# A change to a kernel

A Trainium2 kernel in raw Bass. Each change is traced through the code before it is run; then its result is given, and at the end why.

## The inputs

From the reference program:

~~~python
D_MODEL = 1024
BATCH = 1
SEQ = 512
DEPTH = 1
N_MEM = 256
XATTN_HEADS = 4
XATTN_HEAD_DIM = D_MODEL // XATTN_HEADS
D_FF = 2816
GLA_HEADS = 4
GLA_DK = 64
GLA_DV = 128
GLA_KEY_W = GLA_HEADS * GLA_DK
GLA_VAL_W = GLA_HEADS * GLA_DV
GATE_RANK = 16
GATE_TAU = 16.0
CHUNK = 64
CONV_W = 512
CONV_K = 3
D_MIX = GLA_VAL_W + CONV_W
EPS = 1e-6
IN_SPLITS = (GLA_KEY_W, GLA_KEY_W, GLA_VAL_W, GLA_VAL_W, GATE_RANK, GATE_RANK,
             CONV_W, CONV_W, CONV_W)
D_IN = sum(IN_SPLITS)
DEPTH_2 = 2
N_MIXERS = 2
N_META = 16
N_HEADS = 16
QK_NOPE_DIM = 64
QK_ROPE_DIM = 32
QK_HEAD_DIM = QK_NOPE_DIM + QK_ROPE_DIM
V_HEAD_DIM = 64
Q_LORA_RANK = 384
KV_LORA_RANK = 256
ROPE_THETA = 10000.0
Q_BLOCK = 128
POOL_WINDOWS = (2, 4, 8, 16)
N_POOL_GROUPS = len(POOL_WINDOWS)
POOL_GROUP_DIM = D_MODEL // N_POOL_GROUPS
CONV_WIDTH = 3
NORM_EPS = 1e-6
N_MLA_LAYERS = len(range(0, DEPTH_2, N_MIXERS))
N_POOL_LAYERS = DEPTH_2 - N_MLA_LAYERS
_drawn_inputs = setup_inputs
def setup_inputs(seed=0):
    out = dict(first_inputs(seed))
    for name, value in second_inputs(seed + 1).items():
        if name != "x":
            out[name + "_2"] = value
    return out
def setup_inputs(seed=0):
    import zlib
    import numpy as np
    out = dict(_drawn_inputs(seed))
    spreads = {}
    factors = {'ffn1_norm': 3.031,
     'gla_norm': 5.481,
     'conv_b': 3.444,
     'xattn_norm': 8.0,
     'mem_norm': 7.861,
     'ffn2_norm': 5.431,
     'ffn_conv_b_2': 5.291}
    for name, (base, spread) in spreads.items():
        noise = np.random.default_rng([zlib.crc32(name.encode()), seed]).standard_normal(out[name].shape)
        drawn = base * np.exp(spread * noise) if base else spread * noise
        out[name] = __import__('jax').numpy.asarray(drawn.astype(out[name].dtype))
    for name, factor in factors.items():
        out[name] = (out[name] * factor).astype(out[name].dtype)
    return out
~~~

## The kernel

This version passes the check below. Parts that the changes do not touch are left out, as marked.

~~~python
from contextlib import ExitStack
import numpy as np
import concourse.bass as bass
from concourse import mybir
F32 = mybir.dt.float32
F32R = mybir.dt.float32r
U32 = mybir.dt.uint32
ALU = mybir.AluOpType
ACT = mybir.ActivationFunctionType
AX = mybir.AxisListType
P = 128
D = 1024
KD = D // P
# ... lines 14 to 23 left out
GH, GDK, GDV, CHUNK = 4, 64, 128, 64
# ... lines 25 to 29 left out
RAW, SPLIT = 4, 2
SLOT = 8 * P
NEG = -float(2 ** 127)
C_ID, C_ONE, C_MF, C_MB, C_NEG, C_NEGM, C_DUP, C_ROPE, C_COR, C_RST = 0, 128, 256, 384, 512, 640, 656, 784, 1312, 1376
C_END = 1888
GROUP_ROWS = (
# ... lines 36 to 46 left out
def constant_tile():
# ... lines 48 to 51 left out
    c[:, C_ONE:C_ONE + P] = 1.0
# ... lines 53 to 65 left out
    for g, w in enumerate(WINDOWS):
# ... lines 67 to 70 left out
class Signal:
    def __init__(self, sem):
        self.sem = sem
        self.order = {}
        self.done = 0
    def declare(self, *keys):
        for k in keys:
            assert k not in self.order, k
            self.order[k] = len(self.order) + 1
    def at(self, key):
        return self.order[key]
    def inc(self, ins, key):
        self.done += 1
        assert self.order[key] == self.done, (key, self.done)
        ins.then_inc(self.sem, 1)
    def wait(self, eng, key):
        eng.wait_ge(self.sem, self.order[key])
class Unit:
    def __init__(self, kt, cols, src, form=None):
        self.kt, self.cols, self.src, self.form = kt, cols, src, form
        self.raw_cols = cols // P * (NOPE + ROPE) if form == "rotary" else cols
# ... lines 92 to 95 left out
def build(nc, A, out):
    ctx = ExitStack()
    with ctx:
        program(nc, ctx, A, out)
def program(nc, ctx, A, out):
    def sb(name, shape, dt=F32, scope=ctx):
        return scope.enter_context(nc.sbuf_tensor(name, shape, dt))
    def sem(name):
        return ctx.enter_context(nc.semaphore(name))
# ... lines 105 to 107 left out
    raw = sb("raw", [P, RAW, SLOT])
    w_hi = sb("w_hi", [P, SPLIT, SLOT], F32R)
    w_lo = sb("w_lo", [P, SPLIT, SLOT], F32R)
    const = sb("const", [P, C_END])
    cols = sb("cols", [P, len(GROUP_ROWS), P])
# ... lines 113 to 118 left out
    ident = const[:, C_ID:C_ID + P]
    ones = const[:, C_ONE:C_ONE + P]
    def column(name, index, tile, n=1):
        for g, group in enumerate(GROUP_ROWS):
            at = 0
            for nm, ix, rows in group:
                if nm == name and ix == index:
                    return cols[:, g, bass.ds(at + tile, n)] if not isinstance(tile, int) else cols[:, g, at + tile:at + tile + n]
                at += rows
        raise KeyError(name)
    start = ExitStack()
    rows = sb("rows", [P, len(GROUP_ROWS), P], scope=start)
    x_in = sb("x_in", [P, S1 // P, D], scope=start)
# ... lines 132 to 213 left out
    end = ExitStack()
    sb("M_place_end", [P, KD, S2], scope=end)
    out_tok = sb("out_tok", [P, S1 // P, D], scope=end)
    end.close()
    PS = [ctx.enter_context(nc.psum_tensor(f"PS{i}", [P, 2, 512], F32)) for i in range(4)]
    raw_loaded = [sem(f"raw_loaded{s}") for s in range(RAW)]
    hi_done = sem("hi_done")
    lo_done = sem("lo_done")
    unit_summed = sem("unit_summed")
    unit_read = sem("unit_read")
    x_hi = sem("x_hi")
    x_lo = sem("x_lo")
    sq_done = sem("sq_done")
    acc_done = sem("acc_done")
    norm_sum = sem("norm_sum")
    norm_ms = sem("norm_ms")
    norm_sd = sem("norm_sd")
    silu_done = sem("silu_done")
    hid_prod = sem("hid_prod")
    hid_hi = sem("hid_hi")
    hid_lo = sem("hid_lo")
    conv_tap = sem("conv_tap")
    conv_mid = sem("conv_mid")
    conv_done = sem("conv_done")
    post_scaled = sem("post_scaled")
# ... lines 239 to 244 stand in the diff
    out_done = sem("out_done")
    dve_step = sem("dve_step")
    act_step = sem("act_step")
    pool_step = sem("pool_step")
    pool_in = sem("pool_in")
    x_ready = Signal(sem("x_ready"))
    cols_ready = sem("cols_ready")
    turned = Signal(sem("turned"))
    pe_mix = Signal(sem("pe_mix"))
    act_mix = Signal(sem("act_mix"))
    dve_mix = Signal(sem("dve_mix"))
    pe_x = Signal(sem("pe_x"))
    act_x = Signal(sem("act_x"))
    dve_x = Signal(sem("dve_x"))
    pe_m = Signal(sem("pe_m"))
    job_summed = Signal(sem("job_summed"))
    job_read = Signal(sem("job_read"))
    act_m = Signal(sem("act_m"))
    dve_m = Signal(sem("dve_m"))
    out_ready = sem("out_ready")
    def tiled(w, kt, c0, width):
        return w[0:kt * P, c0:c0 + width].rearrange("(k p) m -> p k m", p=P)
    def by_tile(w, k0, kt):
        return w[k0 * P:(k0 + kt) * P, :].rearrange("(k p) (f m) -> p k f m", p=P, m=P)
    def ffn_units(wg, wu, wd, u_tile0):
        segs = []
        gv, uv = by_tile(wg, 0, KD), by_tile(wu, 0, KD)
        for f0, n in PARTS:
            body = []
            for a in range(2):
                body.append(Unit(KD, P, lambda i, f=f0 + a: gv[:, :, f + 2 * i, :]))
                body.append(Unit(KD, P, lambda i, f=f0 + a + u_tile0: uv[:, :, f + 2 * i, :]))
            segs.append(Loop(n // 2, body))
            dv = by_tile(wd, f0, n)
            segs.append(Loop(2, [Unit(n, P, lambda i, j=j, dv=dv: dv[:, :, j + 4 * i, :]) for j in range(4)]))
# ... lines 280 to 282 left out
    w_in, w_out = A["w_in"][0], A["w_out"][0]
# ... lines 284 to 293 left out
    w_kv, w_q, w_o = A["xattn_w_kv"][0], A["xattn_w_q"][0], A["xattn_w_o"][0]
# ... lines 295 to 300 left out
    w_dqkv, w_uq, w_ukv, w_mo = A["mla_w_dqkv_2"][0], A["mla_w_uq_2"][0], A["mla_w_ukv_2"][0], A["mla_w_o_2"][0]
# ... lines 302 to 310 left out
    w_pool = A["pool_w_group_2"][0]
    pool_units = [straight(w_pool[g].rearrange("(k p) m -> p k m", p=P), 2, 2 * P) for g in range(4)]
    w_cu, w_cd = A["ffn_w_up_2"], A["ffn_w_down_2"]
    SEGS = []
    PHASE = {}
    def phase(name, segs):
        PHASE[name] = sum(4 * s.count if isinstance(s, Loop) else 1 for s in SEGS)
        SEGS.extend(segs)
    phase("ffn1", ffn_units(A["ffn1_w_gate"][0], A["ffn1_w_up"][0], A["ffn1_w_down"][0], 0))
    phase("mix", mix_units)
    phase("xat", xat_units)
    phase("ffn2", ffn_units(A["ffn2_w_gate"][0], A["ffn2_w_up"][0], A["ffn2_w_down"][0], 0))
# ... lines 323 to 327 left out
    for s in SEGS:
# ... lines 329 to 331 left out
        else:
            FLAT.append(s)
    NUNITS = len(FLAT)
    def raw_view(n, u):
        return raw[:, n % RAW, 0:u.kt * u.raw_cols].rearrange("p (k m) -> p k m", k=u.kt)
    def hi_lo_pieces(n, u, dst):
        s, r = n % SPLIT, n % RAW
        if u.form == "kv":
            v = raw[:, r, 0:u.kt * u.cols].rearrange("p (g t m) -> p g t m", t=2, m=NOPE)
            half = u.kt * u.cols // 2
            cut = [slice(t * half, (t + 1) * half) for t in range(2)]
            return [(dst[:, s, c].rearrange("p (g m) -> p g m", m=NOPE), v[:, :, t, :],
                     w_hi[:, s, c].rearrange("p (g m) -> p g m", m=NOPE)) for t, c in enumerate(cut)]
        if u.form is None:
            w = u.kt * u.cols
            return [(dst[:, s, 0:w], raw[:, r, 0:w], w_hi[:, s, 0:w])]
        g = u.kt * u.cols // P
# ... lines 349 to 356 left out
    def sp_unit(sp, n, it, u):
        if n >= RAW or not (isinstance(it, int) and it == 0):
            sp.wait_ge(lo_done, later(n, it, 1 - RAW))
        sp.dma_start(raw_view(n, u), u.src(it)).then_inc(raw_loaded[n % RAW], 16)
    def walk(eng, step):
        n = 0
        for s in SEGS:
            if isinstance(s, Loop):
                for j, u in enumerate(s.units):
                    step(eng, n + j, 0, u)
                if s.count > 1:
                    with eng.Fori(1, s.count) as it:
                        for j, u in enumerate(s.units):
                            step(eng, n + j, it, u)
                n += 4 * s.count
            else:
                step(eng, n, 0, s)
                n += 1
            yield n
    def pool_unit(pool, n, it, u):
        pool.wait_ge(hi_done, later(n, it, 1))
        pieces = hi_lo_pieces(n, u, w_lo)
        for i, (d, r, h) in enumerate(pieces):
            ins = nc.gpsimd.tensor_tensor(d, r, h.bitcast(F32), ALU.subtract)
        ins.then_inc(lo_done, 1)
    def act_hi(act, n, it, u):
        act.wait_ge(raw_loaded[n % RAW], 16 * (n // RAW + 1) if isinstance(it, int) and it == 0
                    else 16 * it + 16 * (n // RAW + 1))
        if n >= SPLIT or not (isinstance(it, int) and it == 0):
            act.wait_ge(unit_summed, later(n, it, 1 - SPLIT))
        for d, r, _ in hi_lo_pieces(n, u, w_hi):
# ... lines 388 to 394 left out
    def psv(pair, blk):
        return PS[pair][:, 0, :] if blk == 1 else PS[pair][:, :, 0:CW]
# ... lines 397 to 408 left out
    def pe_unit(pe, n, it, u, ahi, alo, outs, ready=None, cols0=0, signal=True, wait=True):
# ... lines 410 to 414 left out
        for k in range(u.kt):
            if ready:
                ready(k)
            c0 = k * u.cols + cols0
# ... lines 419 to 427 left out
    def outs_of(pair, blk):
        return [(PS[pair][:, c, 0:w], c0, w) for c, c0, w in chunks(blk)]
    def pe_norm(pe, s, pair, blk, source=acc, need=None):
        if need is None:
            pe.wait_ge(acc_done, KD * s + KD)
        for ps, c, w in outs_of(pair, blk):
            ins = nc.tensor.matmul(ps, ones, source[:, c:c + w], start=True, stop=True)
        return ins
    def pe_square(pe, s, pair, blk, k):
        pe.wait_ge(sq_done, KD * s + k + 1)
        for ps, c, w in outs_of(pair, blk):
            ins = nc.tensor.matmul(ps, ones, sq[:, k % 2, c:c + w], start=(k == 0), stop=(k == KD - 1))
        ins.then_inc(acc_done, 1)
    def pe_first_unit(pe, n, s, d, blk, free):
        pair = (n + 3) % 4
        if free:
            pe.wait_ge(unit_read, free)
        def ready(k):
            if k:
                pe_square(pe, s, pair, blk, k - 1)
            pe.wait_ge(x_lo, KD * d + k + 1)
        pe_unit(pe, n, 0, FLAT[n], lambda k: hi(k, blk), lambda k: lo(k, blk), outs_of(n % 4, blk), ready)
        pe_square(pe, s, pair, blk, KD - 1)
    def step_link(eng, sm):
        n = [0]
        def link(ins):
            n[0] += 1
            ins.then_inc(sm, 1)
            eng.wait_ge(sm, n[0])
        return link
    block = ctx.enter_context(nc.Block())
# ... lines 459 to 465 stand in the diff
        if count > 2:
            with act.Fori(1, count - 1) as it:
                body(it)
        if count > 1:
            body(count - 1)
    def run_loop(eng, count, body):
        body(0)
        if count > 1:
            with eng.Fori(1, count) as it:
                body(it)
    def static(it):
        return isinstance(it, int)
    def first(it):
        return isinstance(it, int) and it == 0
    def act_split(act, d, m, j, blk, gain):
        nc.scalar.activation(hi(m, blk), xt(m, blk), ACT.Identity, scale=gain(m)).then_inc(x_hi, 1)
    def act_square(act, s, m, j, src, w):
        if not (static(m) and KD * s + m < 2):
            act.wait_ge(acc_done, m + (KD * s - 1))
        nc.scalar.activation(sq[:, j % 2, 0:w], src, ACT.Square).then_inc(sq_done, 1)
    def dve_split(dve, d, m, blk, gain):
        dve.wait_ge(x_hi, m + (KD * d + 1))
        nc.vector.scalar_tensor_tensor(lo(m, blk), xt(m, blk), gain(m), hi(m, blk).bitcast(F32), ALU.mult,
                                       ALU.subtract).then_inc(x_lo, 1)
    def dve_acc(dve, s, m, j, w):
        dve.wait_ge(sq_done, m + (KD * s + 1))
        if static(m) and m == 0:
# ... lines 493 to 503 left out
        act.wait_ge(act_step, act_steps[0])
    def act_rsqrt(act, dst, v):
        act_link(act, nc.scalar.activation(dst, v, ACT.Ln))
        return nc.scalar.activation(dst, dst, ACT.Exp, scale=-0.5)
    def newton(link, r, v, t, s, last=None):
        link(nc.vector.tensor_tensor(t, s, s, ALU.mult))
        link(nc.vector.scalar_tensor_tensor(t, t, -0.5, v, ALU.mult, ALU.mult))
        (last or link)(nc.vector.scalar_tensor_tensor(r, t, 1.5, s, ALU.add, ALU.mult))
    def dve_norm(dve, link, s, pair, blk, rc=0):
        w = width(blk)
        if s in PE_SUMMED:
            dve.wait_ge(acc_done, KD * (s + 1))
        else:
            dve.wait_ge(norm_sum, len([x for x in range(s + 1) if x not in PE_SUMMED]))
        if rc:
            link(nc.vector.tensor_scalar(ms[:, w:w + rc], PS[pair][:, 1, 0:rc], 1.0 / D, EPS, ALU.mult, ALU.add))
        nc.vector.tensor_scalar(sv(ms[:, 0:w], blk), psv(pair, blk), 1.0 / D, EPS, ALU.mult, ALU.add).then_inc(norm_ms, 1)
        dve.wait_ge(norm_sd, s + 1)
        w += rc
        newton(link, rn[:, 0:w], ms[:, 0:w], rt[:, 0:w], sd[:, 0:w])
    def gain_of(name, index):
        return lambda m: column(name, index, m)
    G_FFN1, G_MIX, G_XAT = gain_of("ffn1_norm", 0), gain_of("mix_norm", 0), gain_of("xattn_norm", 0)
    G_MEM, G_FFN2, G_FIN = gain_of("mem_norm", 0), gain_of("ffn2_norm", 0), gain_of("final_norm", None)
    G_PRE = [gain_of("norm_mix_pre_2", i) for i in range(2)]
    G_POST = [gain_of("norm_mix_post_2", i) for i in range(2)]
# ... lines 530 to 558 stand in the diff
                                      ident[0:META, 0:META])
# ... lines 560 to 581 stand in the diff
        for k in range(KD):
            turned.wait(dve, ("x", k))
            x_ready.inc(nc.vector.tensor_copy(xt(k, 1), PS[(k + 2) % 4][:, 0, :]), ("x", k))
            if k:
                dve_split(dve, D_FFN1, k - 1, 1, G_FFN1)
                dve_acc(dve, S_FFN1, k - 1, k - 1, S1)
        dve_split(dve, D_FFN1, KD - 1, 1, G_FFN1)
        dve_acc(dve, S_FFN1, KD - 1, KD - 1, S1)
    def pe_ffn(pe, name, blk, inv, s, d):
        n = PHASE[name]
        n0 = n
        for pi, (f0, nt) in enumerate(PARTS):
            def up(it, n=n, pi=pi):
                for j in range(4):
                    begin = first(it) and pi == 0
                    if begin and j == 0 and s in PE_SUMMED:
                        pe_first_unit(pe, n, s, d, blk, n)
                        continue
                    ready = None
                    if begin and j == 0:
                        ready = lambda k: pe.wait_ge(x_lo, KD * d + k + 1)
                    if begin and j == 3:
                        pe.wait_ge(norm_ms, s + 1)
                    pe_unit(pe, n + j, it, FLAT[n + j], lambda k: hi(k, blk), lambda k: lo(k, blk),
                            outs_of((n + j) % 4, blk), ready)
                    if begin and j == 0:
# ... lines 608 to 613 stand in the diff
                for j in range(4):
                    ready = None
                    if first(it) and j == 0:
                        ready = lambda k: pe.wait_ge(hid_lo, inv * FT + f0 + k + 1)
                    pe_unit(pe, n + j, it, FLAT[n + j], lambda k: h_hi[:, k, 0:width(blk)],
                            lambda k: h_lo[:, k, 0:width(blk)], outs_of((n + j) % 4, blk), ready)
            run_loop(pe, 2, down)
            n += KD
    def act_ffn(act, name, blk, inv, s, after):
        n = PHASE[name]
        w = width(blk)
        cb = (inv - 2) * FT
        for pi, (f0, nt) in enumerate(PARTS):
            count = nt // 2
            def look(it, n, j, count):
                if static(it):
                    if n + j + 2 + 4 * it < NUNITS:
                        act_hi(act, n + j + 2, it, FLAT[n + j + 2 + 4 * it])
                else:
                    act_hi(act, n + j + 2, it, FLAT[n + (j + 2) % 4])
            def up(it, n=n, pi=pi, f0=f0, count=count):
                for a in range(2):
                    g = (inv * FT + f0 + a) + 2 * it
                    look(it, n, 2 * a, count)
                    if first(it) and pi == 0 and a == 0:
                        act_sqrt(act, s, w)
# ... lines 640 to 657 left out
            def down(it, n=n, pi=pi):
                for j in range(4):
                    look(it, n, j, 2)
                    if pi == len(PARTS) - 1:
# ... lines 662 to 670 left out
    def dve_ffn(dve, link, name, blk, inv, s, after):
# ... lines 672 to 680 left out
        for pi, (f0, nt) in enumerate(PARTS):
            def up(it, n=n, f0=f0):
                for a in range(2):
                    g = (inv * FT + f0 + a) + 2 * it
                    f = (f0 + a) + 2 * it
                    for b, (buf, cv_) in enumerate(((g_buf, g_conv), (u_buf, u_conv))):
                        m = n + 2 * a + b
                        dst = buf[:, 2:2 + w] if blk == 2 else buf[:, 0:w]
                        dve.wait_ge(unit_summed, later(m, it, 1))
                        nc.vector.tensor_tensor(sv(dst, blk), psv(m % 4, blk), r, ALU.mult).then_inc(unit_read, 1)
                        if blk == 2:
                            ci = (2 * (cb + f0 + a) + b + 1) + 4 * it
                            ft = f + FT if b else f
                            dve.wait_ge(conv_tap, ci)
                            nc.vector.scalar_tensor_tensor(cv_[:, :], buf[:, 1:1 + w], tap(inv - 2, 1, ft), cv_[:, :],
                                                           ALU.mult, ALU.add).then_inc(conv_mid, 1)
                            dve.wait_ge(conv_mid, ci)
                            nc.vector.scalar_tensor_tensor(cv_[:, :], buf[:, 0:w], tap(inv - 2, 0, ft), cv_[:, :],
                                                           ALU.mult, ALU.add).then_inc(conv_done, 1)
                    up_src = u_conv if blk == 2 else u_buf
                    if blk == 2:
                        dve.wait_ge(conv_done, (2 * (cb + f0 + a) + 2) + 4 * it)
                    else:
                        dve.wait_ge(unit_read, later(n, it, 2 * a + 2))
                    dve.wait_ge(silu_done, g + 1)
                    nc.vector.tensor_tensor(hid[:, 0:w], g_act[:, 0:w], up_src[:, 0:w], ALU.mult).then_inc(hid_prod, 1)
# ... lines 707 to 712 stand in the diff
                for j in range(4):
                    m = j + 4 * it
                    dve.wait_ge(unit_summed, later(n, it, j + 1))
                    ps = psv((n + j) % 4, blk)
                    if pi:
                        dve.wait_ge(unit_read, later(n_down, it, j + 1))
                    if blk == 1:
                        nc.vector.scalar_tensor_tensor(xt(m, 1), ps, 0.5, xt(m, 1), ALU.mult, ALU.add).then_inc(unit_read, 1)
                    elif pi == 0:
                        nc.vector.tensor_copy(sv(M[:, m, :], 2), ps).then_inc(unit_read, 1)
                    else:
                        nc.vector.tensor_tensor(sv(M[:, m, :], 2), ps, sv(M[:, m, :], 2), ALU.add).then_inc(unit_read, 1)
                    if pi == len(PARTS) - 1:
                        after(m, j)
            run_loop(dve, 2, down)
            n_down = n
            n += KD
    def pe_post(pe, s, n):
        pe.wait_ge(unit_read, n)
        pe_norm(pe, s, n % 4, 2).then_inc(norm_sum, 1)
    def dve_post(dve, link, i, s, n, gain, d_next=None, g_next=None):
        dve_norm(dve, link, s, n % 4, 2)
        for k in range(KD + 2):
            if k < KD:
                if k >= 3:
                    dve.wait_ge(post_added, KD * i + k - 2)
                nc.vector.scalar_tensor_tensor(post_t[:, k % 3, 0:S2], M[:, k, :], gain(k), rn[:, 0:S2], ALU.mult,
# ... lines 740 to 753 left out
    def pe_out(pe):
        pe.wait_ge(post_added, 4 * KD)
        for t in range(S1 // P):
            for k in range(KD):
                ins = nc.tensor.transpose(PS[t][:, k // 4, (k % 4) * P:(k % 4 + 1) * P],
                                          X[:, k, META + t * P:META + (t + 1) * P], ident)
            turned.inc(ins, ("out", t))
    def dve_out(dve):
        for t in range(S1 // P):
            turned.wait(dve, ("out", t))
            nc.vector.tensor_copy(out_tok[:, t, :].rearrange("p (c w) -> p c w", c=2), PS[t][:, :, :]).then_inc(out_ready, 1)
    pe_mix.declare("lg", *[("kt", i) for i in range(4)], *[("ds", i) for i in range(4)],
                   ("att", 0), ("att", 1), ("o", 0), ("att", 2), ("o", 1), ("att", 3),
                   ("osum", 0), ("o", 2), ("osum", 1), ("o", 3), ("osum", 2), ("osum", 3))
    act_mix.declare("abs", "exp", "ln", "eq", "es", "ek", *[("r", j) for j in range(4)], *[("ktc", i) for i in range(4)],
                    *[("tap", j) for j in range(4)],
                    ("osq", 0), ("osq", 1), ("osd", 0), ("osq", 2), ("osd", 1), ("osq", 3), ("osd", 2), ("osd", 3))
    dve_mix.declare("gz", *[("min", i) for i in range(4)], "scan", "diff", ("qin", 0), ("qin", 1), ("kst", 0), ("kst", 1),
# ... lines 772 to 779 left out
    def side_of(c):
        at = c // 2
        return SIDE[2 * (c % 2) + at // 2][:, at % 2 * 256:(at % 2 + 1) * 256]
    def pe_mixer(pe):
# ... lines 784 to 823 left out
        for i in range(4):
            for t in range(4):
                ins = nc.tensor.transpose(SIDE[i][:, t * P:(t + 1) * P], t3[:, i, t * P:(t + 1) * P], ident)
# ... lines 827 to 887 left out
        for j in range(KD):
# ... lines 889 to 891 left out
            pe_unit_order(pe, m, H, L, 1, lambda at: pe.wait_ge(x_lo, KD * D_MIXO + at + 1) if j == 0 else None)
    def pe_unit_order(pe, n, ahi, alo, blk, ready):
# ... lines 894 to 897 left out
        for at, k in enumerate(MIXO_ORDER):
            ready(at)
            wh, wl = w_hi[:, s, k * P:(k + 1) * P], w_lo[:, s, k * P:(k + 1) * P]
            for ps, c, w in outs_of(n % 4, blk):
                nc.tensor.matmul(ps, wh, ahi(k)[:, c:c + w], start=(at == 0), stop=False)
                nc.tensor.matmul(ps, wh, alo(k)[:, c:c + w], start=False, stop=False)
                ins = nc.tensor.matmul(ps, wl, ahi(k)[:, c:c + w], start=False, stop=(at == u.kt - 1))
        ins.then_inc(unit_summed, 1)
    osq = [o_sq[:, h % 2, :] for h in range(4)]
    def act_mixer(act):
# ... lines 908 to 910 left out
        act.dma_start(gate_w[0:16, 0:256], A["gate_fwd_w"][0]).then_inc(small_in, 16)
        act.dma_start(gate_w[16:32, 256:512], A["gate_bwd_w"][0]).then_inc(small_in, 16)
# ... lines 913 to 978 left out
        act.dma_start(mem_in[:, :, :], A["mem"][0].rearrange("(t p) d -> p t d", p=P)).then_inc(x_loaded, 16)
# ... lines 980 to 990 left out
    def act_split_all(act, d, gain, n):
        act.wait_ge(unit_summed, n)
        for m in range(KD):
            act_split(act, d, m, m, 1, gain)
    def dve_split_all(dve, d, gain):
        for m in range(KD):
            dve_split(dve, d, m, 1, gain)
    def dve_mixer(dve, link):
# ... lines 999 to 1021 left out
        reset = const[:, C_RST:C_RST + S1]
# ... lines 1023 to 1055 left out
        def states(i):
            pe_mix.wait(dve, ("ds", i))
            order = range(0, NCH - 1) if i < 2 else range(NCH - 1, 0, -1)
            step = 1 if i < 2 else -1
            for at, c in enumerate(order):
                for a in range(2):
                    p0 = GDK * a
                    ds = side_of(c)[p0:p0 + GDK, a * GDV:(a + 1) * GDV]
                    to = state[p0:p0 + GDK, i, c + step, :]
                    if at == 0:
                        ins = nc.vector.tensor_copy(to, ds)
                    else:
                        ins = nc.vector.scalar_tensor_tensor(to, state[p0:p0 + GDK, i, c, :], dec[p0:p0 + GDK, i, c:c + 1], ds,
                                                             ALU.mult, ALU.add)
                    if at == NCH - 2 and a == 1:
# ... lines 1071 to 1103 left out
        def masked(h):
# ... lines 1105 to 1107 left out
            for d in range(2):
                mask = const[:, (C_MF, C_MB)[d]:(C_MF, C_MB)[d] + P].bitcast(U32)
# ... lines 1110 to 1140 left out
    pe_x.declare(*[("mt", k) for k in range(KD)], "msum", ("s", 0), ("s", 1),
                 *[x for i in range(16) for x in (([("s", i + 2)] if i < 14 else []) + [("t", i)]
                                                  + ([("pv", i // 4 - 1)] if i % 4 == 0 and i else []))], ("pv", 3))
    act_x.declare(*[(a, k) for k in range(KD) for a in ("mhi", "msq")], "msd", ("p", 0), ("p", 1),
                  *[x for i in range(16) for x in ((("tc", i),) if i >= 14 else (("tc", i), ("p", i + 2)))])
    dve_x.declare(*[(a, k) for k in range(KD) for a in ("mlo", "macc")], "mms", "mrn", ("max", 0),
# ... lines 1147 to 1149 left out
    def pe_xat(pe):
# ... lines 1151 to 1154 left out
        for k in range(KD):
# ... lines 1156 to 1158 left out
            for t in range(2):
                ins = nc.tensor.transpose(SIDE[k % 4][:, t * P:(t + 1) * P], mem_in[:, t, k * P:(k + 1) * P], ident)
# ... lines 1161 to 1204 left out
        def turn(i):
# ... lines 1206 to 1208 left out
            for mt in range(2):
                ins = nc.tensor.transpose(XT[:, mt * P:(mt + 1) * P], xp[:, i % 3, mt * P:(mt + 1) * P], ident)
# ... lines 1211 to 1341 left out
    def act_fin(act):
        act_sqrt(act, S_FIN, S1)
        for k in range(KD):
            x_ready.wait(act, ("fin", k))
            act_split(act, D_MLA, k, k, 2, G_PRE[0])
            act_square(act, S_MLA, k, k, X[:, k, :], S2)
    def dve_fin(dve, link):
        dve_norm(dve, link, S_FIN, (PHASE["ffn2"] + 68) % 4, 1)
        for k in range(KD + 1):
            if k < KD:
                x_ready.inc(nc.vector.scalar_tensor_tensor(xt(k, 1), xt(k, 1), G_FIN(k), rn[:, 0:S1], ALU.mult, ALU.mult),
                            ("fin", k))
            if k:
                dve_split(dve, D_MLA, k - 1, 2, G_PRE[0])
    ITEMS = (4, 2, 1, 3, 0)
    KEYS = {j: META + P * j for j in range(5)}
    QROW = {j: max(META + P * (j - 1), 0) for j in range(5)}
    TOK0 = {j: max(META + P * (j - 1), 0) for j in range(5)}
    OFF = {}
    for j in ITEMS:
        OFF[j] = sum(KEYS[i] for i in ITEMS[:ITEMS.index(j)])
    WIDE = PS[0][:, :, :].rearrange("p b c -> p (b c)")
    PLACE = {4: WIDE[:, 0:528], 2: WIDE[:, 528:800], 1: WIDE[:, 800:944], 3: PS[1][:, 0, 0:400], 0: PS[1][:, 0, 400:416]}
    GROUPS = ((4, 2, 1), (3, 0))
    SEQ = [(h, j) for h in range(MH) for j in ITEMS]
    NI = len(ITEMS)
    def group_of(j):
        return [g for g in GROUPS if j in g][0]
    class Job:
        def __init__(self, unit, kind, at, last):
            self.unit, self.kind, self.at, self.last = unit, kind, at, last
    def kv_jobs(t):
        at = [("k", (a, c)) for a in range(2) for c in range(2)] + [("v", (0, 1)), ("v", (2, 3)), ("v", (4,))]
        return [Job(3 * t, kind, (t,) + x if kind == "k" else (t, x), i == len(at) - 1) for i, (kind, x) in enumerate(at)]
# ... lines 1376 to 1385 stand in the diff
    job_read.declare(*[(j.kind, j.at) for j in JOBS if not j.last])
    JOB_BANKS = [PS[1][:, 1, :], PS[2][:, 0, :], PS[2][:, 1, :], PS[3][:, 0, :], PS[3][:, 1, :], PS[0][:, 0, :], PS[0][:, 1, :],
                 PS[1][:, 0, :]]
    def job_bank(job):
        at = JOBS.index(job)
        return JOB_BANKS[at % len(JOB_BANKS)] if at < len(FIRST_JOBS) else JOB_BANKS[0]
    def job_wait(eng, job, n, signal, unit_signal):
        if job.last:
            eng.wait_ge(unit_signal, n + job.unit + 1)
        else:
            signal.wait(eng, (job.kind, job.at))
    def pe_mla_order():
        o = [("s", 0, j) for j in ITEMS]
        for x, (h, j) in enumerate(SEQ):
            o.append(("t", h, j))
            if h + 1 < MH and j == 1:
                o += [("s", h + 1, i) for i in GROUPS[0]]
            if h + 1 < MH and j == 0:
                o += [("s", h + 1, i) for i in GROUPS[1]]
            if x:
                o.append(("pv",) + SEQ[x - 1])
        return o + [("pv",) + SEQ[-1]]
    PROBS_AT = {4: (), 2: ((0, 3), (0, 0)), 1: (), 3: ((1, 4),), 0: ((1, 2), (1, 1))}
    def act_mla_order():
        o = [("p", 0, j) for j in GROUPS[0]]
        for x, (h, j) in enumerate(SEQ):
# ... lines 1412 to 1422 left out
    def dve_mla_order():
        o = [("max", 0, j) for j in GROUPS[0]]
        for x, (h, j) in enumerate(SEQ):
            o.append(("pn", h, j))
# ... lines 1427 to 1430 left out
    pe_m.declare("sums", "dup", *pe_mla_order())
    act_m.declare(*[(a, t) for t in range(5) for a in ("chi", "csq")], "qsd", "kvsd", "krope", *act_mla_order())
    dve_m.declare(*[(a, t) for t in range(5) for a in ("clo", "cacc")], "kr", "qms", "kvms", "krope", "ct", "rkv", "masks",
# ... lines 1434 to 1442 left out
    def pe_mla(pe):
# ... lines 1444 to 1452 left out
        for pair, src in ((0, acc), (1, r_kv)):
            for ps, c, w in outs_of(pair, 2):
# ... lines 1455 to 1459 left out
        for ps, c, w in outs_of(3, 2):
            ins = nc.tensor.matmul(ps, const[NOPE:, C_DUP:C_DUP + P], q4[NOPE:, 1, c:c + w], start=True, stop=True)
# ... lines 1462 to 1464 left out
        for job in FIRST_JOBS:
            pe_job(pe, n, job)
# ... lines 1467 to 1469 left out
        for x, (h, j) in enumerate(SEQ):
# ... lines 1471 to 1486 left out
    def pe_job(pe, n, job):
        at = JOBS.index(job)
        before = at - (len(JOB_BANKS) if at < len(FIRST_JOBS) else 1)
        if before >= 0:
            job_wait(pe, JOBS[before], n, job_read, unit_read)
        m = n + job.unit
        pe.wait_ge(lo_done, m + 1)
        s, bank = m % SPLIT, job_bank(job)
        if job.kind == "v":
            for i, j in enumerate(job.at[1]):
# ... lines 1497 to 1501 left out
        else:
            _, a, c = job.at
            x_hi_, x_lo_, kt = (cq_hi, cq_lo, 3) if job.kind == "q" else (ckv_hi, ckv_lo, 2)
# ... lines 1505 to 1509 left out
        if job.last:
            ins.then_inc(unit_summed, 1)
        else:
            job_summed.inc(ins, (job.kind, job.at))
# ... lines 1514 to 1527 left out
        else:
            nc.tensor.matmul(dst, q, k, start=True, stop=False)
            w = min(P, KEYS[j])
            ins = nc.tensor.matmul(dst[:, KEYS[j] - w:], m0, m1[:, 0:w], start=False, stop=True)
        pe_m.inc(ins, ("s", h, j))
    def pe_turn(pe, x):
        h, j = SEQ[x]
        dve_m.wait(pe, ("pn", h, j))
        if x:
            act_m.wait(pe, ("tc",) + SEQ[x - 1])
        for i in range(1, j + 1):
            k0 = OFF[j] + TOK0[i]
            nc.tensor.transpose(PS[2][:, 0, (i - 1) * P:i * P], pr[:, h % 2, k0:k0 + P], ident)
        pe_m.inc(nc.tensor.transpose(PS[2][0:META, 1, 0:P], pr[:, h % 2, OFF[j]:OFF[j] + META], ident), ("t", h, j))
    def pe_values(pe, x):
        h, j = SEQ[x]
        if j == ITEMS[0] and h >= 2:
            dve_m.wait(pe, ("ol", h - 2, 1))
        act_m.wait(pe, ("tc", h, j))
        p0 = VD * (h % 2)
        nq = META if j == 0 else P
        dst = PS[3][p0:p0 + VD, 1, 0:P] if j == 4 else PS[3][p0:p0 + VD, 0, TOK0[j]:TOK0[j] + nq]
        for i in range(j + 1):
            kk = META if i == 0 else P
            ins = nc.tensor.matmul(dst, v4[0:kk, h // 4 % 2, i, h % 4 * VD:(h % 4 + 1) * VD], pt[0:kk, x % 2, i, 0:nq],
                                   start=(i == 0), stop=(i == j))
# ... lines 1554 to 1560 stand in the diff
        act_sqrt(act, S_MLA, S2)
        for t in range(5):
            hi_to(act, n + t + 2)
            act.wait_ge(unit_read, n + t + 1)
            h, _, g, _, _ = latent(t)
            act_m.inc(nc.scalar.activation(h, cq[:, t % 3, :], ACT.Identity, scale=g), ("chi", t))
            if t >= 2:
                dve_m.wait(act, ("cacc", t - 2))
            act_m.inc(nc.scalar.activation(sq[:, t % 2, 0:S2], cq[:, t % 3, :], ACT.Square), ("csq", t))
        hi_to(act, n + 7)
        dve_m.wait(act, "qms")
        act_m.inc(act_rsqrt(act, sd[:, 0:S2], ms[:, 0:S2]), "qsd")
        dve_m.wait(act, "kvms")
        act_m.inc(act_rsqrt(act, kv_sd, kv_ms), "kvsd")
        n += 6
        hi_to(act, n + 1)
        dve_m.wait(act, "krope")
        for i in range(4, 8):
            ins = nc.scalar.activation(two(k8[NOPE:, i, :]), PS[3][NOPE:, :, 0:CW], ACT.Copy)
        act_m.inc(ins, "krope")
        hi_to(act, n + 3)
        def probs(h, j):
            dve_m.wait(act, ("max", h, group_of(j)[-1]))
            if h >= 2:
                pe_m.wait(act, ("t", h - 2, j))
            act_m.inc(nc.scalar.activation(prob(h, j), PLACE[j], ACT.Exp, bias=mst[:, h, j, 0:1], accum_out=mst[:, h, j, 1:2]),
# ... lines 1587 to 1606 left out
        for x, (h, j) in enumerate(SEQ):
            t, i = x // (4 * NI), x % (4 * NI)
            if i in HI_AT:
                hi_to(act, n + min(3 * t + HI_AT[i], 3 * MH // 4 + 1))
# ... lines 1611 to 1622 left out
    def dve_mla(dve, link):
# ... lines 1624 to 1626 left out
        for t in range(5):
# ... lines 1628 to 1631 left out
            h, l, g, a, at = latent(t)
# ... lines 1633 to 1635 left out
            if at == 0:
# ... lines 1637 to 1641 left out
        rope = const[:, C_ROPE:C_ROPE + S2]
# ... lines 1643 to 1662 left out
        link(nc.vector.tensor_copy(mask_r[:, 0, :], ident))
        dve_m.inc(nc.vector.tensor_copy(mask_r[:, 1, :], const[:, C_NEG:C_NEG + P]), "masks")
        n += 6
        for job in FIRST_JOBS:
            dve_job(dve, n, job)
# ... lines 1668 to 1674 left out
        def lower(h):
            p0 = VD * (h % 2)
            for i, (c0, c1, src) in enumerate(((0, 400, PS[3][p0:p0 + VD, 0, 0:400]), (400, S2, PS[3][p0:p0 + VD, 1, 0:P]))):
# ... lines 1678 to 1682 left out
        for x, (h, j) in enumerate(SEQ):
# ... lines 1684 to 1696 left out
    def dve_job(dve, n, job):
        job_wait(dve, job, n, job_summed, unit_summed)
        bank, r = job_bank(job), []
        if job.kind == "q":
            p, a, c = job.at
            cols_ = slice(c * CW, (c + 1) * CW)
            r.append(nc.vector.tensor_tensor(q4[:, (2 * p + a) % 4, cols_], bank[:, 0:CW], ct[:, cols_], ALU.mult))
        elif job.kind == "k":
            t, a, c = job.at
            cols_ = slice(c * CW, (c + 1) * CW)
            for i in range(2):
                p0 = NOPE * i
                r.append(nc.vector.tensor_tensor(k8[0:NOPE, (4 * t + 2 * a + i) % 8, cols_], bank[p0:p0 + NOPE, 0:CW],
                                                 r_kv[p0:p0 + NOPE, cols_], ALU.mult))
        else:
            t, tiles = job.at
            for i, j in enumerate(tiles):
                rows_ = META if j == 0 else P
                r.append(nc.vector.tensor_scalar(v4[0:rows_, t % 2, j, :], bank[0:rows_, i * 256:(i + 1) * 256],
                                                 r_kv[0:rows_, S2 + j:S2 + j + 1], None, ALU.mult))
        if job.last:
            r[-1].then_inc(unit_read, 1)
        else:
            job_read.inc(r[-1], (job.kind, job.at))
    pool_mixed = Signal(sem("pool_mixed"))
    pool_evac = Signal(sem("pool_evac"))
    pool_mixed.declare(*range(4))
    pool_evac.declare(*range(0, KD, 2))
# ... lines 1725 to 1773 left out
    def window_sums(add, a, dst, win):
        src, span, turn = a, 1, 0
        while span < win:
            to, lo_ = dst[turn], 2 * span - 1
            add(to[:, :, lo_:], src[:, :, lo_:], src[:, :, lo_ - span:S2 + 16 - span])
            src, span, turn = to, 2 * span, 1 - turn
# ... lines 1780 to 1782 left out
    def pool_windows(pool):
        pool.wait_ge(pool_in, 1)
        steps = [0]
        def add(to, a, b):
# ... lines 1787 to 1789 left out
            nc.gpsimd.tensor_tensor(to, a, b, ALU.add).then_inc(pool_step, 1)
        window_sums(add, group_in(3), (pd[:, 0, :, :], pd[:, 1, :, :]), WINDOWS[3])
    def dve_pool(dve, link):
# ... lines 1793 to 1802 left out
                if mt:
                    ins.then_inc(unit_read, 1)
                else:
                    pool_evac.inc(ins, m)
        link(normed(6))
        normed(7).then_inc(pool_in, 1)
        for g, win in enumerate(WINDOWS):
            if g < 3:
                link(normed(2 * g))
                link(normed(2 * g + 1))
                src = window_sums(lambda to, a, b: link(nc.vector.tensor_tensor(to, a, b, ALU.add)), group_in(g), (pb, pc), win)
            else:
                dve.wait_ge(pool_step, 4)
                src = pd[:, 1, :, :]
            cor = const[:, C_COR + 16 * g:C_COR + 16 * (g + 1)]
            for k in range(2):
                link(nc.vector.tensor_tensor(src[:, k, 16:32], src[:, k, 16:32], cor, ALU.mult))
            pool_mixed.inc(nc.vector.scalar_tensor_tensor(mixed[:, 2 * g:2 * g + 2, :], src[:, :, 16:], 1.0 / win,
                                                          group_in(g)[:, :, 16:], ALU.mult, ALU.subtract), g)
            pool_mixed.wait(dve, g)
            for k in (2 * g, 2 * g + 1):
                dve.wait_ge(x_hi, KD * D_POOL + k + 1)
                nc.vector.tensor_tensor(lo(k, 2), mixed[:, k, :], hi(k, 2).bitcast(F32), ALU.subtract).then_inc(x_lo, 1)
            if g:
                evacuate(g - 1)
# ... lines 1828 to 1837 stand in the diff
            sp.dma_start(out[0, t * P:(t + 1) * P, :], out_tok[:, t, :]).then_inc(out_done, 16)
        sp.wait_ge(out_done, 16 * (S1 // P))
    @block.gpsimd
    def _(pool):
        after = {PHASE[name] + 1: i for i, name in enumerate(("cffn0", "pool", "cffn1"))}
        def step(pool, n, it, u):
            pool_unit(pool, n, it, u)
            if static(it) and n in after:
                pool_post(pool, after[n])
                if n == PHASE["pool"] + 1:
                    pool_windows(pool)
        for _ in walk(pool, step):
            pass
        pool_post(pool, 3)
    @block.scalar
    def _(act):
        act_start(act)
        act_ffn(act, "ffn1", 1, 0, S_FFN1, lambda m, j: (act_split(act, D_MIX, m, j, 1, G_MIX),
                                                         act_square(act, S_MIX, m, j, xt(m, 1), S1)))
        act_mixer(act)
        act_xat(act)
        act_ffn(act, "ffn2", 1, 1, S_FFN2, lambda m, j: act_square(act, S_FIN, m, j, xt(m, 1), S1))
        act_fin(act)
        act_mla(act)
        act_post(act, 0, S_MLAP, S_CF0, D_CF0, G_FPRE[0])
        act_ffn(act, "cffn0", 2, 2, S_CF0, lambda m, j: act_square(act, S_CF0P, m, j, M[:, m, :], S2))
# ... lines 1864 to 1870 left out
    def _(pe):
# ... lines 1872 to 1886 left out
    def _(dve):
        link = step_link(dve, dve_step)
        dve_start(dve)
# ... lines 1890 to 1910 left out
def kernel(**inputs):
# ... lines 1912 to 1915 left out
    for name in INPUTS + ("const",):
        a = constant_tile() if name == "const" else np.ascontiguousarray(inputs[name])
# ... lines 1918 to 1923 left out
~~~

## The check

Each version is built for the chip and then run in the instruction-level simulator with its race detector on. The run must end, and the outputs must be finite and agree with the reference within bounds. A version can fail by a data race, a semaphore race, a deadlock, NaN or inf, wrong values, a read of memory that it has not written, or a refusal by the build. The simulator fills memory that was never written with NaN and refuses most reads of bytes that still belong to an earlier tile.

## Change 1, to the kernel above

~~~diff
--- before.py
+++ after.py
@@ -239,6 +239,7 @@
     post_added = sem("post_added")
     const_in = sem("const_in")
     rows_in = sem("rows_in")
+    gain_in = sem("gain_in")
     x_loaded = sem("x_loaded")
     meta_loaded = sem("meta_loaded")
     small_in = sem("small_in")
@@ -459,7 +460,7 @@
     S_FFN1, S_MIX, S_XAT, S_FFN2, S_FIN, S_MLA, S_MLAP, S_CF0, S_CF0P, S_POOL, S_POOLP, S_CF1, S_CF1P = range(13)
     PE_SUMMED = (S_MLA, S_CF0, S_POOL, S_POOLP, S_CF1)
     D_FFN1, D_MIX, D_MIXO, D_XAT, D_XATO, D_FFN2, D_MLA, D_CF0, D_POOL, D_CF1 = range(10)
-    turned.declare("cols", "meta", *[("x", k) for k in range(KD)], *[("out", t) for t in range(4)])
+    turned.declare("gain", "meta", *[("x", k) for k in range(KD)], "cols", *[("out", t) for t in range(4)])
     x_ready.declare("meta", *[("x", k) for k in range(KD)], *[("fin", k) for k in range(KD)])
     def act_loop(act, count, body):
         body(0)
@@ -530,29 +531,34 @@
     G_FPRE = [gain_of("norm_ffn_pre_2", i) for i in range(2)]
     G_FPOST = [gain_of("norm_ffn_post_2", i) for i in range(2)]
     GROUP_SIZES = [sum(r for _, _, r in group) for group in GROUP_ROWS]
-    def act_start(act):
+    def row_loads():
+        loads = []
         for g, group in enumerate(GROUP_ROWS):
             at = 0
             for name, index, n in group:
                 v = A[name]
                 for ix in ((index,) if isinstance(index, int) else index or ()):
                     v = v[ix]
-                act.dma_start(rows[at:at + n, g, :], v.rearrange("(f p) -> f p", p=P)).then_inc(rows_in, 16)
+                loads.append((rows[at:at + n, g, :], v.rearrange("(f p) -> f p", p=P)))
                 at += n
+        return loads
+    ROW_LOADS = row_loads()
+    ACT_ROWS = 10
+    def act_start(act):
+        act.dma_start(*ROW_LOADS[0]).then_inc(gain_in, 16)
         act.dma_start(meta_in[:, :], A["meta_tokens_2"]).then_inc(meta_loaded, 16)
+        for to, v in ROW_LOADS[1:ACT_ROWS]:
+            act.dma_start(to, v).then_inc(rows_in, 16)
         hi_to(act, 1)
-        act.wait_ge(cols_ready, len(GROUP_ROWS))
+        act.wait_ge(cols_ready, 1)
         for k in range(KD):
             x_ready.wait(act, ("x", k))
             act_split(act, D_FFN1, k, k, 1, G_FFN1)
             act_square(act, S_FFN1, k, k, xt(k, 1), S1)
-    NDMA = sum(len(g) for g in GROUP_ROWS)
     def pe_start(pe):
         pe.wait_ge(const_in, 16)
-        pe.wait_ge(rows_in, 16 * NDMA)
-        for g, n in enumerate(GROUP_SIZES):
-            ins = nc.tensor.transpose(PS[0][:, g // 4, (g % 4) * P:(g % 4) * P + n], rows[0:n, g, :], ident[0:n, 0:n])
-        turned.inc(ins, "cols")
+        pe.wait_ge(gain_in, 16)
+        turned.inc(nc.tensor.transpose(PS[0][:, 1, 0:KD], rows[0:KD, 0, :], ident[0:KD, 0:KD]), "gain")
         pe.wait_ge(meta_loaded, 16)
         for k in range(KD):
             ins = nc.tensor.transpose(PS[1][:, 1, k * META:(k + 1) * META], meta_in[:, k * P:(k + 1) * P],
@@ -560,22 +566,28 @@
         turned.inc(ins, "meta")
         pe.wait_ge(x_loaded, 16 * (S1 // P))
         for k in range(KD):
-            pair = (k + 2) % 4
-            if k == 2:
-                pe.wait_ge(cols_ready, len(GROUP_ROWS))
-            if k == 3:
-                x_ready.wait(pe, "meta")
             if k >= 4:
                 x_ready.wait(pe, ("x", k - 4))
             for t in range(S1 // P):
-                ins = nc.tensor.transpose(PS[pair][:, 0, t * P:(t + 1) * P], x_in[:, t, k * P:(k + 1) * P], ident)
+                ins = nc.tensor.transpose(PS[(k + 2) % 4][:, 0, t * P:(t + 1) * P], x_in[:, t, k * P:(k + 1) * P], ident)
             turned.inc(ins, ("x", k))
         x_ready.wait(pe, ("x", KD - 1))
-    def dve_start(dve):
+    def pe_rows(pe):
+        pe.wait_ge(const_in, 32)
+        pe.wait_ge(rows_in, 16 * (len(ROW_LOADS) - 1))
+        for g, n in enumerate(GROUP_SIZES):
+            ins = nc.tensor.transpose(PS[g // 4][:, 1, (g % 4) * P:(g % 4) * P + n], rows[0:n, g, :], ident[0:n, 0:n])
+        turned.inc(ins, "cols")
+    def dve_rows(dve):
         turned.wait(dve, "cols")
         for g, n in enumerate(GROUP_SIZES):
-            nc.vector.tensor_copy(cols[:, g, 0:n], PS[0][:, g // 4, (g % 4) * P:(g % 4) * P + n]).then_inc(cols_ready, 1)
-        dve.wait_ge(cols_ready, len(GROUP_ROWS))
+            n0 = 0 if g else KD
+            ins = nc.vector.tensor_copy(cols[:, g, n0:n], PS[g // 4][:, 1, (g % 4) * P + n0:(g % 4) * P + n])
+        ins.then_inc(cols_ready, 1)
+    def dve_start(dve):
+        turned.wait(dve, "gain")
+        nc.vector.tensor_copy(cols[:, 0, 0:KD], PS[0][:, 1, 0:KD]).then_inc(cols_ready, 1)
+        dve.wait_ge(cols_ready, 1)
         turned.wait(dve, "meta")
         x_ready.inc(nc.vector.tensor_copy(X[:, :, 0:META], PS[1][:, 1, 0:KD * META].rearrange("p (k t) -> p k t", k=KD)),
                     "meta")
@@ -608,6 +620,8 @@
                         if n:
                             pe.wait_ge(unit_read, n)
                         pe_norm(pe, s, (n + 3) % 4, blk).then_inc(norm_sum, 1)
+                if first(it) and pi == 0 and n == 0:
+                    pe_rows(pe)
             run_loop(pe, nt // 2, up)
             n += 2 * nt
             def down(it, n=n, f0=f0):
@@ -707,6 +721,8 @@
                     dve.wait_ge(hid_hi, g + 1)
                     nc.vector.tensor_tensor(h_lo[:, a + 2 * it, 0:w], hid[:, 0:w], h_hi[:, a + 2 * it, 0:w].bitcast(F32),
                                             ALU.subtract).then_inc(hid_lo, 1)
+                if first(it) and n == 0:
+                    dve_rows(dve)
             run_loop(dve, nt // 2, up)
             n += 2 * nt
             def down(it, n=n, pi=pi, n_down=n_down):
@@ -1376,10 +1392,11 @@
     def q_jobs(p):
         return [Job(3 * (p // 2) + 1 + p % 2, "q", (p, a, c), a == 1 and c == 1) for a in range(2) for c in range(2)]
     FIRST_JOBS = kv_jobs(0) + q_jobs(0)
+    JOB_TILES = (0, 1, 2, 3, 5, 6, 7, 8, 10, 11, 12, 13, 14, 15, 16)
     JOB_AT = {}
     for t in range(MH // 4):
         beside = q_jobs(2 * t + 1) + (kv_jobs(t + 1) + q_jobs(2 * t + 2) if t + 1 < MH // 4 else [])
-        for i, job in enumerate(beside):
+        for i, job in zip(JOB_TILES, beside):
             JOB_AT[4 * NI * t + i] = job
     JOBS = FIRST_JOBS + [JOB_AT[x] for x in sorted(JOB_AT)]
     job_summed.declare(*[(j.kind, j.at) for j in JOBS if not j.last])
@@ -1554,7 +1571,7 @@
         pe_m.inc(ins, ("pv", h, j))
     def prob(h, j):
         return pr[:, h % 2, OFF[j]:OFF[j] + KEYS[j]]
-    HI_AT = {6: 4, 13: 5, 17: 6}
+    HI_AT = {6: 4, 14: 5, 18: 6}
     def act_mla(act):
         n = PHASE["mla"]
         hi_to(act, n + 2)
@@ -1828,10 +1845,17 @@
         evacuate(3)
     @block.sync
     def _(sp):
-        sp.dma_start(const[:, :], A["const"]).then_inc(const_in, 16)
+        front = C_ONE + P
+        sp.dma_start(const[:, 0:front], A["const"][:, 0:front]).then_inc(const_in, 16)
         for t in range(S1 // P):
             sp.dma_start(x_in[:, t, :], A["x"][0, t * P:(t + 1) * P, :]).then_inc(x_loaded, 16)
-        for _ in walk(sp, sp_unit):
+        def step(sp, n, it, u):
+            sp_unit(sp, n, it, u)
+            if static(it) and n == RAW - 1:
+                for to, v in ROW_LOADS[ACT_ROWS:]:
+                    sp.dma_start(to, v).then_inc(rows_in, 16)
+                sp.dma_start(const[:, front:], A["const"][:, front:]).then_inc(const_in, 16)
+        for _ in walk(sp, step):
             pass
         for t in range(S1 // P):
             sp.wait_ge(out_ready, t + 1)
~~~

### Trace

1. Hunks in order.
 - A semaphore `gain_in` is added.
 - `turned` is declared as gain, meta, x0..x7, cols, out0..out3.
 - `act_start` loads row 0 on `gain_in` and nine more on `rows_in`; `pe_start` turns only the gain into `PS[0][:, 1, 0:8]`.
 - The `cols_ready` and `meta` waits leave the x loop. New `pe_rows` and `dve_rows` use `PS[g // 4][:, 1]` and `cols`.
 - `pe_ffn` and `dve_ffn` call them after the first `up` body when `n == 0`.
 - `JOB_TILES` spreads the 15 jobs over tiles 0..16 and `HI_AT` moves to 6, 14, 18.
 - SP loads `const` in two DMAs, both on `const_in`, and the remaining rows between them.

2. Order of `turned`. PE increments it for gain, meta, the eight x keys, then cols in `pe_rows`, then out. That equals the declaration. `x_ready` keeps its order: meta, x0..x7, fin. The assertion in `inc` holds.

3. PSUM in the start. Does dropping the `meta` wait at k=3 collide? Transposes for k=3 write `PS[(3 + 2) % 4][:, 0]`, which is `PS[1]` bank 0, while DVE reads meta from `PS[1][:, 1]`. These are different banks. For k=2 PE writes `PS[0][:, 0]`, and gain sits in `PS[0][:, 1]`, again another bank. For k=4, `x_ready.wait(pe, ("x", k - 4))` frees `PS[2][:, 0]`. This closes.

4. PSUM in `pe_rows`. It writes bank 1 of `PS[0]` and `PS[1]`. DVE's reads of gain and meta precede its x copies, and PE waits `("x", KD - 1)`, the later DVE increment. With blk 1, `outs_of` and `psv` use the 512 columns of bank 0, so the units and the norm stay off bank 1. This closes for up to eight groups.

5. Does the delayed cols step deadlock? PE runs units 0..3, then waits `const_in` 32 and all rows. SP issues them after unit 3. For n=0..3 and `it == 0`, the condition `n >= RAW or not (...)` in `sp_unit` is false, so SP has no `lo_done` wait before them. DVE finishes its first body, then waits for cols; `pe_rows` waits on nothing from DVE. `rows_in` gets 9 increments from ACT and `len(ROW_LOADS) - 10` from SP, together `16 * (len(ROW_LOADS) - 1)`. There is no cycle, and this wait takes the whole total.

6. Who fills `cols`? `cols[:, 0, 0:KD]` is written by `dve_start` and `cols[:, 0, KD:n]` by `dve_rows`, so ACT's reads of the first gains overlap no late write. ACT waits `cols_ready` 1 before them. G_MIX is first needed in the last `down`, behind later DVE increments than the copies. Whether row load 0 really is `ffn1_norm` with eight rows rests on left-out lines of `GROUP_ROWS`. `rows` also lives longer, in scope `start`; what may share its bytes is in the left-out lines 132 to 213, so no finding is made on that.

7. Jobs. Does a later tile miss its consumer? `beside` holds 4 + 7 + 4 = 15 jobs, and `JOB_TILES` has 15 entries.
 - q(2t+1) stays at tiles 0..3; its scores, for local head 2, start at tile 7 (h local 1, j=1).
 - kv(t+1) runs at 5, 6, 7, 8, 10, 11, 12 and q(2t+2) at 13..16. The next group's first scores come at tile 17 (h local 3, j=1).
 - Every job therefore precedes its tile. In the last t only four jobs remain and `zip` stops at them.

8. `HI_AT`. Splitting unit u needs unit u-2 summed.
 - At 6, unit 3t+4 needs 3t+2, summed at tile 3.
 - At 14, unit 3t+5 needs 3t+3, summed at tile 12.
 - At 18, unit 3t+6 needs 3t+4, summed at tile 16.
 - Unit 3t+3 for tile 5 was split at 18 of the previous t; unit 3t+4 for tile 13 at 6. Old tile 13 would have followed the sum too closely, and the new values keep the distance. This closes.

9. `const_in`. Before, one DMA raised it to 16. Now `sp.dma_start(const[:, 0:front], ...).then_inc(const_in, 16)` comes first and `sp.dma_start(const[:, front:], ...).then_inc(const_in, 16)` later. Which waits sit between them on SP? There are four x_in loads without waits, then units 0..3 with no `lo_done` wait (step 5), then row loads without waits. The guard `static(it) and n == RAW - 1` is met once, at n=3 in the first loop's static pass. So SP issues the second DMA without learning that the first has landed.

10. Does anything else order the two? PE's `pe.wait_ge(const_in, 16)` in `pe_start` sends nothing back to SP before that issue. The Trainium skill's page on DMA (Bandwidth & Descriptors) says that each of up to 16 engines posts its own +1, that completion is not FIFO per issuing engine, and that two DMAs in flight on one semaphore can let a threshold pass before the first has fully landed. `const_in >= 16` can thus be met, for example, by 15 increments of the front DMA and 1 of the tail.

11. What would the mixed 16 allow? PE's first transpose reads `ident[0:KD, 0:KD]` from the front block, and the x transposes read all of `ident`. Part of that front may still be in flight. The wait is meant for the front alone and has two possible sources of increments. The wait at 32 in `pe_rows` is exact, but the one at 16 is not.

12. Do the other shared semaphores have the same fault? `gain_in` has one DMA and `meta_loaded` one in the printed lines. `rows_in` and the start's `x_loaded` are waited on at the sum of everything issued up to there. The `mem_in` load on `x_loaded` is issued in the mixer, after ACT has consumed the x tiles that stand behind PE's wait. Only `const_in` has an intermediate threshold with the next DMA already allowed in flight.

13. Weighing. Orders, banks, job tiles and the split schedule hold. The ambiguous wait is in the program on every schedule, at the first PE instructions, and a race detector can report it without the data being wrong. Since it concerns which increments meet a wait, the forecast is a semaphore race. The remaining doubts are a detector that takes DMAs of one queue as ordered, and the unseen placement beside `rows`.

Verdict before the run: it fails with a semaphore race (chance of passing: 30 in 100).

### Result

The version failed with a semaphore race.

~~~text
SemaphoreRace: SP (I-83) increments semaphore 124:const_in from 16 to 32 and is not ordered after PE (I-5480)'s wait for it >= 16, which can be met by SP (I-52) (incremented it to 16) and also by this update: on hardware the wait may pass after either.
~~~

## Trying a fix

Steps 9 to 11 found it: I-52 is the front load of `const`, SP's I-83 the tail load and PE's I-5480 the `const_in` wait for 16. The tail needs another semaphore; `rows_in` serves, because `pe_rows` waits for its whole total.

~~~diff
--- before.py
+++ after.py
@@ -574,6 +574,5 @@
         x_ready.wait(pe, ("x", KD - 1))
     def pe_rows(pe):
-        pe.wait_ge(const_in, 32)
-        pe.wait_ge(rows_in, 16 * (len(ROW_LOADS) - 1))
+        pe.wait_ge(rows_in, 16 * len(ROW_LOADS))
         for g, n in enumerate(GROUP_SIZES):
             ins = nc.tensor.transpose(PS[g // 4][:, 1, (g % 4) * P:(g % 4) * P + n], rows[0:n, g, :], ident[0:n, 0:n])
@@ -1855,5 +1854,5 @@
                 for to, v in ROW_LOADS[ACT_ROWS:]:
                     sp.dma_start(to, v).then_inc(rows_in, 16)
-                sp.dma_start(const[:, front:], A["const"][:, front:]).then_inc(const_in, 16)
+                sp.dma_start(const[:, front:], A["const"][:, front:]).then_inc(rows_in, 16)
         for _ in walk(sp, step):
             pass
~~~

`const_in` now has one load, so its 16 means the front alone. `rows_in` gets `len(ROW_LOADS) - 1` row loads and one tail load, exactly the total awaited. The early split load stays, and no semaphore is added. The remaining risk is a second fault behind the first: a reader of the tail in left-out lines that is not ordered after `cols`, or bytes shared with the longer-lived `rows`. Chance of passing: 80 in 100.

The patched version passed the check.

The run confirms the repair in the simulator with its race detector; the patched version was not run on a chip. It cures the fault: `const_in` at 16 now stands for the front load alone, and `16 * len(ROW_LOADS)` counts 9 row loads from ACT, `len(ROW_LOADS) - 10` from SP and the tail. Nothing is given up, since `pe_rows` already waited for rows and tail. The job schedule passed only together with the rest.

## Why change 1 failed

The rule is in the message: an update that can also meet a wait has to be ordered after it. An increment ordered after those that the wait counted would be safe too, but SP waits for no landing of the front load, so neither order exists. Before change 1, one DMA was the only source of the semaphore in the printed lines. A chip could be harmed, by the account of the Trainium skill's page on DMA: PE could transpose with parts of `ident` still in flight. How often that would happen was not run.

The trace in hindsight. The forecast was right. Step 9 found the unordered second DMA, and step 10 tied it to the wait at 16. One clause of step 8 is false: the new `HI_AT` values do not keep the distance. The old splits at 13 and 17 stood three tiles after the sums at 10 and 14, while the new ones at 14 and 18 stand two tiles after the sums at 12 and 16. The order still holds, so the forecast does not suffer. Recounted: 4 + 7 + 4 = 15 jobs match the 15 tiles, with kv ending at tile 12 and q on 13 to 16. Step 8 rests on the left-out body of `hi_to`, and step 6 on the left-out `GROUP_ROWS` and placements. The message settles step 13's doubt whether DMAs of one queue count as ordered: they do not here. The patched version keeps the row layout, placement and job schedule, so the simulator met no fault in them.

To carry over. When one DMA is split into two on the same semaphore, check every wait below the new total: unless the second DMA is issued only after that wait has passed, or after the first has landed, the two parts must not share the semaphore.
